# A change to a kernel

A Trainium2 kernel in raw Bass. Each change is traced through the code before it is run; then its result is given, and at the end why.

## The inputs

From the reference program:

~~~python
D_MODEL = 1024
BATCH = 1
SEQ = 256
DEPTH = 2
HEAD_DIM = 64
N_RET = 6
N_NSA = 6
N_KV = 2
HPG = N_NSA // N_KV
N_GM = 4
GM_DIM = 64
RET_W = N_RET * HEAD_DIM
NSA_W = N_NSA * HEAD_DIM
GM_W = N_GM * GM_DIM
MIX_W = RET_W + NSA_W + GM_W
RET_CHUNK = 128
CMP_LEN = 32
CMP_STRIDE = 16
SEL_BLOCK = 64
N_SEL = 16
WINDOW = 512
Q_BLOCK = 128
GM_CHUNK = 128
N_BUCKETS = 32
MAX_DISTANCE = 128
ROPE_THETA = 10000.0
D_FF = -(-8 * D_MODEL // (3 * 256)) * 256
SPLIT_SIZES = (RET_W, RET_W, RET_W, RET_W, NSA_W, 3 * 2 * N_KV * HEAD_DIM, 3 * N_NSA, 2 * GM_W)
IN_W = sum(SPLIT_SIZES)
EPS = 1e-6
BIG = 1e9
NEG = -1e30
N_EVEN = (DEPTH + 1) // 2
N_ODD = DEPTH // 2
HGRN_DIM = D_MODEL // 2
HGRN_HEAD_DIM = 128
HGRN_HEADS = HGRN_DIM // HGRN_HEAD_DIM
HGRN_CHUNK = 64
S5_DIM = D_MODEL - HGRN_DIM
S5_GROUP = 16
S5_GROUPS = S5_DIM // S5_GROUP
S5_STATE = 64
S5_DT_MIN = 1e-3
S5_DT_MAX = 1e-1
EVEN_IN = 4 * HGRN_DIM + S5_DIM
MLA_HEADS = 8
MLA_Q_RANK = 384
MLA_KV_RANK = 256
CONV_W = 3
def setup_inputs(seed=0):
    out = dict(first_inputs(seed))
    for name, value in second_inputs(seed + 1).items():
        if name != "x":
            out[name + "_2"] = value
    return out
def setup_inputs(seed=0):
    import zlib
    import numpy as np
    out = dict(_drawn_inputs(seed))
    spreads = {}
    factors = {'nsa_q_gain': 8.0,
     'nsa_k_gain': 8.0,
     'gm_b': 5.1,
     'norm_mix_g_2': 3.899,
     'norm_ffn_g_2': 3.883,
     'final_norm_g_2': 8.285,
     'hgrn_norm_g_2': 8.0,
     's5_a_re_2': 64.0,
     's5_a_im_2': 47.624,
     's5_log_dt_2': 50.2,
     's5_b_re_2': 64.0,
     's5_b_im_2': 64.0,
     's5_c_re_2': 64.0,
     's5_c_im_2': 64.0,
     's5_b_glu_2': 25.153,
     'mla_q_norm_g_2': 8.0,
     'mla_kv_norm_g_2': 8.0,
     'ffn_conv_b_2': 5.701}
    for name, (base, spread) in spreads.items():
        noise = np.random.default_rng([zlib.crc32(name.encode()), seed]).standard_normal(out[name].shape)
        drawn = base * np.exp(spread * noise) if base else spread * noise
        out[name] = __import__('jax').numpy.asarray(drawn.astype(out[name].dtype))
    for name, factor in factors.items():
        out[name] = (out[name] * factor).astype(out[name].dtype)
    return out
~~~

## The kernel

This version passes the check below. Parts that the changes do not touch are left out, as marked.

~~~python
from contextlib import ExitStack
import numpy as np
import concourse.bass as bass
from concourse import mybir
F32 = mybir.dt.float32
F32R = mybir.dt.float32r
I32 = mybir.dt.int32
ALU = mybir.AluOpType
ACT = mybir.ActivationFunctionType
AX_X = mybir.AxisListType.X
P = 128
T = 256
NT = T // P
D = 1024
KC = D // P
DEPTH = 2
HD = 64
NH = 6
HPG = 3
RET_W = NH * HD
IN_W = 3218
O_RQ, O_RK, O_RV, O_RG = 0, RET_W, 2 * RET_W, 3 * RET_W
O_NQ = 4 * RET_W
O_KV = O_NQ + RET_W
O_NG = O_KV + 768
O_GM = O_NG + 18
GM_W = 256
NCMP = 15
# ... lines 29 to 31 left out
FSTEP = 2
# ... lines 33 to 37 left out
NBUCKET = 32
LINE = 512
HG = 4
HC = 64
# ... lines 42 to 45 left out
MQ, MKV, MR, MN, MV = 384, 256, 64, 128, 128
# ... lines 47 to 53 left out
def shape_constants():
    f = np.float32
    p = np.arange(P)
    ident = np.eye(P, dtype=f)
    triu = (p[:, None] <= p[None, :]).astype(f)
    tri64 = np.concatenate([triu[:HC, :HC], triu[:HC, :HC]], 0)
    causal = np.zeros((P, T), f)
# ... lines 61 to 64 left out
    rope = np.stack([np.cos(ang), np.sin(ang)], 1).astype(f)
    rope = rope.reshape(NT, P, 2, half).transpose(1, 0, 2, 3)
# ... lines 67 to 69 left out
    decay = dec[:, :P, :].transpose(1, 0, 2).astype(f)
# ... lines 71 to 75 left out
    onehot = np.zeros((NBUCKET + 1, LINE), f)
# ... lines 77 to 79 left out
    cmask = (tok[:, None] >= cend[None]).astype(f).reshape(NT, P, NCMP).transpose(1, 0, 2)
    gmask = (((p // 16) % 2)[:, None] == np.arange(2)[None]).astype(f)
    freq = (f(10000.0) ** (-np.arange(0, MR, 2, dtype=f) / f(MR))).astype(f)
    return {
        "const_ident": ident, "const_triu": triu, "const_tri64": tri64, "const_causal": causal,
        "const_rope": rope, "const_decay": decay, "const_onehot": onehot, "const_cmask": cmask,
        "const_gmask": gmask, "const_freq": np.tile(freq[None], (P, 1)),
# ... lines 87 to 89 left out
        self.own, self.others = {}, {}
    def made(self, sem):
        self.own[sem.name] = self.own.get(sem.name, 0) + 1
        return self.own[sem.name]
    def next(self, sem, n=1):
        self.others[sem.name] = self.others.get(sem.name, 0) + n
        return self.others[sem.name]
# ... lines 97 to 99 left out
    def turn(self):
        return self.free[self.n % len(self.free)], self.n // len(self.free)
    def fill(self, name):
        self.at[name] = self.n
        self.n += 1
        return self.bank(name)
    def bank(self, name):
        return self.t[:, self.at[name] % len(self.full), :]
    def fills(self, name):
        return self.full[self.at[name] % len(self.full)], 1
    def filled(self, name):
        return self.full[self.at[name] % len(self.full)], self.at[name] // len(self.full) + 1
    def frees(self, name):
        return self.free[self.at[name] % len(self.free)], 1
    def freed(self, name):
        return self.free[self.at[name] % len(self.free)], self.at[name] // len(self.free) + 1
# ... lines 116 to 152 left out
def build(nc, a, out):
    ctx = ExitStack()
    with ctx:
        def sb(name, shape, dt=F32):
            return ctx.enter_context(nc.sbuf_tensor(name, shape, dt))
        def sem(name):
            return ctx.enter_context(nc.semaphore(name))
        bias_line = nc.dram_tensor("bias_line", [NH, P, LINE], F32, kind="Internal")
        x = sb("x", [P, NT, D])
        rows = sb("rows", [P, NT, D])
        hTh = sb("hTh", [P, KC, T], F32R)
        hTl = sb("hTl", [P, KC, T], F32R)
        NRAW, NPAIR, PIECE = 3, 3, 2048
        wraw = sb("wraw", [P, NRAW, PIECE])
        wpair = sb("wpair", [P, NPAIR, 2, PIECE], F32R)
        ident = sb("ident", [P, P])
        triu = sb("triu", [P, P])
        tri64 = sb("tri64", [P, HC])
        causal = sb("causal", [P, T])
        rope = sb("rope", [P, NT, 2, HD // 2])
        cmask = sb("cmask", [P, NT, NCMP])
        gmask = sb("gmask", [P, 2])
        freq = sb("freq", [P, MR // 2])
        NVEC = 97
        vecs = sb("vecs", [P, 3, NVEC])
# ... lines 178 to 183 stand in the diff
        sg = sb("sg", [P, 4, T])
        stage = sg[:].rearrange("p (b k) n -> p b (k n)", b=2)
        lbt = sb("lbt", [P, 16])
# ... lines 187 to 193 stand in the diff
                self.at = 0
            def __call__(self, pattern=None, n=0, rows=P, **dims):
                v = arena[0:rows, self.at:self.at + n]
                self.at += n
                assert self.at <= ARENA, self.at
# ... lines 199 to 201 left out
        decay = c1("p (h n) -> p h n", NH * T, h=NH)
        bias = c1("p (h n) -> p h n", NH * 3 * P, h=NH)
        peT = c1("p (j k) -> p j k", 2 * DEPTH * CMP_LEN, rows=HD, j=2 * DEPTH)
        gains = c1("p (l k d) -> p l k d", DEPTH * 4 * HD, l=DEPTH, k=4)
        gmws = c1("p (l g n) -> p l g n", DEPTH * 4 * P, l=DEPTH, g=4)
        cw2 = c1("p (j n) -> p j n", DEPTH * 2 * HD, rows=HD, j=2 * DEPTH)
# ... lines 208 to 216 left out
        onehot, line = blocks[0:NBUCKET + 1, 0:LINE], blocks[0:NH, LINE:2 * LINE]
# ... lines 218 to 224 left out
        vn = c1("p (t n) -> p t n", NT * GM_W, t=NT)
# ... lines 226 to 242 left out
        qTe = c2("p (h n) -> p h n", HG * T, h=HG)
# ... lines 244 to 261 left out
        zT = kk.rearrange("p t h n -> p (t h n)").rearrange("p (h n) -> p h n", h=4)
# ... lines 263 to 290 left out
        fg = c3(None, D)
        accum = ctx.enter_context(nc.psum_tensor("accum", [P, 4, COLS], F32))
        work = ctx.enter_context(nc.psum_tensor("work", [P, 4, COLS], F32))
        acc = Banks(accum, [sem(f"acc_full{i}") for i in range(4)], [sem(f"acc_free{i}") for i in range(4)])
        wk = Banks(work, [sem(f"work_full{i}") for i in range(4)], [sem(f"work_free{i}") for i in range(4)])
# ... lines 296 to 326 left out
        for g in range(5):
            if g in (2, 3):
                panel(("even", g), a["even_w_in_2"][0], D, (g * COLS, (g + 1) * COLS))
            else:
                for q in range(2):
                    c = g * COLS + q * T
                    piece((("even", g), q), a["even_w_in_2"][0][:, c:c + T].rearrange("(c p) n -> p c n", p=P), PIECE, c=KC)
        panel("glu", a["s5_w_glu_2"][0], SD, (0, SD))
        ODD_COLS = [(0, 512), (512, 704)]
        for g in range(2):
            panel(("out", 2, g), a["even_w_out_2"][0], D, OUT_COLS[g])
            panel(("out", 3, g), a["odd_w_out_2"][0], D, OUT_COLS[g])
            panel(("odd", g), a["odd_w_in_2"][0], D, ODD_COLS[g])
        for q in range(4):
# ... lines 341 to 347 stand in the diff
          head_sums head_scale nsa_rows nsa_turned blocks_ready blocks_read gelu_ready
          h1_ready kc_raw kc_rows kTc_ready scores_ready probs_ready probsT_ready pv_done
          cmp_scores cmp_exp cmp_probs cmp_turned gates_ready gm_rows silu_ready mixed
# ... lines 351 to 353 left out
          scanned states_ready s5_z glu_tanh z_gated
          odd_ready odd_rows odd_T qrope_rows qrope_T
# ... lines 356 to 365 stand in the diff
        vec(V_FFN, 16, a["ffn_norm"].rearrange("l (c p) -> (l c) p", p=P))
        vec(V_MIX2, 16, a["norm_mix_g_2"].rearrange("l (c p) -> (l c) p", p=P))
# ... lines 368 to 373 left out
        vec(V_GMB, 8, a["gm_b"].rearrange("l g p -> (l g) p"))
        vec(V_HG, 4, a["hgrn_norm_g_2"].rearrange("l (c p) -> (l c) p", p=P))
# ... lines 376 to 390 stand in the diff
        P2 += [(prm[:, 0, :], pview("s5_a_re_2")), (prm[:, 1, :], pview("s5_a_im_2"))]
        for g in range(2):
            P2.append((prm[64 * g:64 * g + 64, 2, :],
                       a["s5_log_dt_2"][0].rearrange("(i g) -> g i", g=2)[g].partition_broadcast(64)))
        block = ctx.enter_context(nc.Block())
        @block.tensor
        def _(pe):
            ln, own = Counts(), S["pe_chain"]
            mm = nc.tensor.matmul
            tr = nc.tensor.transpose
            def turn_rows(n, src, blocks):
                for t in range(NT):
                    for q in range(blocks // 4):
                        pe.wait_ge(*wk.turn())
                        b = wk.fill(("T", n, t, q))
                        for k in range(4):
                            c = (4 * q + k) * P
                            i = tr(b[:, k * P:(k + 1) * P], src[:, t, c:c + P], ident[:])
                        i.then_inc(*wk.fills(("T", n, t, q)))
# ... lines 410 to 420 left out
            def rows_by(name, width):
# ... lines 422 to 426 left out
                for u in range(KC // per):
                    pe.wait_ge(*W.parts((name, u)))
                    w = [m.rearrange("p (c n) -> p c n", c=per) for m in W.pair()]
                    for t in range(NT):
                        for k in range(per):
                            c = u * per + k
                            i = mm3(b[t][:, 0:width], hT_at(c, slice(t * P, (t + 1) * P)), [m[:, k, :] for m in w], c == 0, c == KC - 1)
                        if u == KC // per - 1:
                            i.then_inc(*acc.fills(name + (t,)))
                    if u < KC // per - 1:
                        piece_used(i)
# ... lines 438 to 445 stand in the diff
                    rows_by(("out", l, g), COLS)
            def ffn(n, tag):
                hT_of(n)
                y = []
                for q in range(4):
                    pe.wait_ge(*acc.turn())
                    y.append(acc.fill(("y", tag, q)))
                def gate_up(f):
# ... lines 454 to 456 left out
                    w = [m.rearrange("p (c h n) -> p c h n", c=KC, h=2) for m in W.pair()]
                    for h in range(2):
                        for c in range(KC):
                            i = mm3(b[:, h * T:(h + 1) * T], [m[:, c, h, :] for m in w], hT_at(c, slice(0, T)), c == 0, c == KC - 1)
                    i.then_inc(*wk.fills(("gu", tag, f)))
                    W.used(*wk.filled(("gu", tag, f)))
                def down(s):
# ... lines 464 to 473 stand in the diff
                                if f == FC - 1:
# ... lines 475 to 480 left out
                for s in range(NSTEP):
                    for f in range(FSTEP * s, FSTEP * s + FSTEP):
                        gate_up(f)
# ... lines 484 to 489 stand in the diff
                pe.wait_ge(*wk.turn())
                b = wk.fill(("vec", k))
                tr(b[:, 0:n], vraw[0:n, k, :], ident[0:n, 0:n]).then_inc(*wk.fills(("vec", k)))
            pe.wait_ge(*wk.turn())
            b = wk.fill(("pe",))
            tr(b[0:HD, 0:P], peraw, ident[:]).then_inc(*wk.fills(("pe",)))
            pe.wait_ge(*wk.turn())
            b = wk.fill(("line",))
            mm(b[0:NH, :], relb[:], onehot, start=True, stop=True).then_inc(*wk.fills(("line",)))
# ... lines 499 to 729 left out
            for n in range(NCH):
# ... lines 731 to 733 left out
                for h in range(HG):
                    dst = o[t][po:po + HC, h * P:(h + 1) * P]
# ... lines 736 to 740 left out
            for q in range(5):
                if q < 4:
                    for k in range(4):
                        pe.wait_ge(*wk.turn())
                        j = wk.n % 4
                        b = wk.fill(("bu", q, j))
# ... lines 747 to 752 stand in the diff
                    pe.wait_ge(*acc.turn())
                    b = acc.fill(("sy", q - 1))
                    for j in range(4):
                        r = slice(32 * j, 32 * j + 32)
                        mm(b[r, 0:T], cT[:, 0, q - 1, r], cz[:, j, :], start=True, stop=False)
                        mm(b[r, 0:T], cT[:, 1, q - 1, r], sz[:, j, :], start=False, stop=False)
                        mm(b[r, 0:T], cT[:, 1, q - 1, r], cw[:, j, :], start=False, stop=False)
                        i = mm(b[r, 0:T], cT[:, 2, q - 1, r], sw[:, j, :], start=False, stop=True)
                    i.then_inc(*acc.fills(("sy", q - 1)))
            pe.wait_ge(*W.load(("glu", 0)))
            w = W.plain().rearrange("p (c n) -> p c n", c=4)
            pe.wait_ge(S["s5_z"], ln.next(S["s5_z"], 4))
            for q in range(2):
                pe.wait_ge(*acc.turn())
                b = acc.fill(("glu", q))
                for k in range(2):
                    for c in range(4):
# ... lines 770 to 782 stand in the diff
            hT_of(("mix", 3))
            for g, (c0, c1_) in enumerate(ODD_COLS):
                rows_by(("odd", g), c1_ - c0)
            pe.wait_ge(S["odd_rows"], ln.next(S["odd_rows"]))
            for t in range(NT):
# ... lines 788 to 796 left out
                tr(b[:, 2 * P:3 * P], kr[:, t, :], ident[:]).then_inc(*wk.fills(("oT", t, 1)))
# ... lines 798 to 884 left out
        def _(act):
            ln, own = Counts(), S["act_chain"]
            fn = nc.scalar.activation
            def norm():
# ... lines 889 to 900 stand in the diff
                    act.wait_ge(*W.loaded(k))
                    if k >= NPAIR:
                        act.wait_ge(*W.emptied(k))
                    fn(W.pair(k)[0], W.source(k), ACT.Copy).then_inc(S["w_high"], 1)
                    highs[0] = k + 1
            def hT_high(n, t, q):
                act.wait_ge(*wk.freed(("T", n, t, q)))
                fn(hTh[:, 4 * q:4 * q + 4, t * P:(t + 1) * P], stage[:, q, :].rearrange("p (k n) -> p k n", k=4), ACT.Copy).then_inc(S["hT_high"], 1)
# ... lines 909 to 913 left out
            def mixed_high(l):
                for t in range(NT):
                    for q in range(2):
                        act.wait_ge(*wk.filled(("T", ("mixed", l), t, q)))
                        b = wk.bank(("T", ("mixed", l), t, q)).rearrange("p (k n) -> p k n", k=4)
                        fn(hTh[:, 4 * q:4 * q + 4, t * P:(t + 1) * P], b, ACT.Copy).then_inc(S["hT_high"], 1)
            def s5_steps(s):
                if s == 2:
                    act.wait_ge(S["s5_params_in"], 16 * len(P2))
# ... lines 923 to 934 left out
            def ffn(n, tag):
                normed_high(n)
                v = vecs[:, tag - 1, :] if tag >= 2 else None
                for s in range(NSTEP):
# ... lines 939 to 942 left out
                    for f in chunks:
# ... lines 944 to 949 left out
                        else:
                            fn(sg[:, f % 4, :], b[:, 0:T], ACT.Identity, scale=v[:, 44 + f:45 + f], bias=v[:, 66 + f:67 + f]).then_inc(S["conv_in"], 1)
# ... lines 952 to 955 left out
                    split_high(1)
                    for f in chunks:
                        act.wait_ge(*wk.freed(("gu", tag, f)))
                        if s >= 2:
                            act.wait_ge(S["down_done"], (NSTEP - 1) * tag + s - 1)
# ... lines 961 to 983 stand in the diff
                    for t in range(NT):
                        act.wait_ge(*acc.filled(("in", l, g, t)))
                        b = acc.bank(("in", l, g, t))
                        fn(proj[:, t, c0:c1_], b[:, 0:c1_ - c0], ACT.Copy).then_inc(*acc.frees(("in", l, g, t)))
                    if g < 5:
                        split_high(1)
                split_high(1)
                for t in range(NT):
                    for k, dst in enumerate((qTr, kTr)):
                        act.wait_ge(*wk.filled(("rT", l, t, k)))
                        b = wk.bank(("rT", l, t, k))
                        fn(dst[:, :, t * P:(t + 1) * P], b[:, 0:384].rearrange("p (b n) -> p b n", b=3), ACT.Copy).then_inc(*wk.frees(("rT", l, t, k)))
# ... lines 996 to 998 left out
                fn(gate.rearrange("p t h b -> p t (h b)"), proj[:, :, O_NG:O_GM], ACT.Tanh, scale=0.5).then_inc(S["gates_ready"], 1)
                act.wait_ge(S["gates_ready"], ln.made(S["gates_ready"]))
                for j in range(2):
                    act.wait_ge(*wk.filled(("aT", l, j)))
                    b = wk.bank(("aT", l, j))
                    fn(aT[:, j].rearrange("p g n -> p (g n)"), b[0:HD, :], ACT.Copy).then_inc(*wk.frees(("aT", l, j)))
# ... lines 1005 to 1059 left out
            for g in (1, 0, 2, 3, 4):
                if g < 4:
                    split_high(1)
                for q in range(2):
                    act.wait_ge(*acc.filled(("even", g, q)))
                    b = acc.bank(("even", g, q))
                    if g == 1:
                        fn(lf[:, 2 * q:2 * q + 2, :].rearrange("p h n -> p (h n)"), b, ACT.Tanh, scale=0.5).then_inc(*acc.frees(("even", g, q)))
                    elif g in (0, 4):
                        dst = qTe if g == 0 else uT
                        fn(dst[:, 2 * q:2 * q + 2, :].rearrange("p h n -> p (h n)"), b, ACT.Copy).then_inc(*acc.frees(("even", g, q)))
                    else:
                        fn(eg[:, q, (g - 2) * 512:(g - 1) * 512], b, ACT.Copy).then_inc(*acc.frees(("even", g, q)))
# ... lines 1073 to 1082 left out
            fn(bcum, bcum, ACT.Exp, scale=-1.0).then_inc(S["hg_exp"], 1)
# ... lines 1084 to 1086 left out
            for t in range(NT):
                act.wait_ge(*wk.filled(("kkT", t)))
                b = wk.bank(("kkT", t))
                fn(kk[:, t].rearrange("p h n -> p (h n)"), b, ACT.Copy).then_inc(*wk.frees(("kkT", t)))
# ... lines 1091 to 1096 stand in the diff
                act.wait_ge(S["s5_z"], ln.made(S["s5_z"]))
            for q in range(2):
                act.wait_ge(*acc.filled(("glu", q)))
                b = acc.bank(("glu", q))
                for k in range(2):
                    i = fn(qTe[:, 2 * q + k, :], b[:, k * T:(k + 1) * T], ACT.Tanh, scale=0.5, bias=small2[:, 8 + 2 * q + k:9 + 2 * q + k])
                    if k:
                        i.then_inc(*acc.frees(("glu", q)))
                        act.wait_ge(*acc.freed(("glu", q)))
                    else:
                        i.then_inc(own, 1)
# ... lines 1108 to 1119 stand in the diff
            act.wait_ge(S["pos_arg"], ln.next(S["pos_arg"]))
            act.dma_start(fg, a["final_norm_g_2"].partition_broadcast(P)).then_inc(S["mla_in"], 16)
            fn(mang[:, 1], mang[:, 0], ACT.Abs).then_inc(own, 1)
            act.wait_ge(own, ln.made(own))
            fn(mang[:, 2], mang[:, 1], ACT.Sin, scale=-1.0, bias=halfpi[:]).then_inc(own, 1)
# ... lines 1125 to 1129 left out
            for g, (c0, c1_) in enumerate(ODD_COLS):
                for t in range(NT):
                    act.wait_ge(*acc.filled(("odd", g, t)))
                    b = acc.bank(("odd", g, t))
                    fn(oin[:, t, c0:c1_], b[:, 0:c1_ - c0], ACT.Copy).then_inc(*acc.frees(("odd", g, t)))
            for q in range(4):
                act.wait_ge(*acc.filled(("qn", q)))
                b = acc.bank(("qn", q))
                fn(qnT[:, 2 * q:2 * q + 2, :].rearrange("p h n -> p (h n)"), b, ACT.Copy).then_inc(*acc.frees(("qn", q)))
                act.wait_ge(*acc.filled(("qr", q)))
                b = acc.bank(("qr", q))
                fn(qr[:, :, q * P:(q + 1) * P], b[:, 0:T].rearrange("p (t n) -> p t n", t=NT), ACT.Copy).then_inc(*acc.frees(("qr", q)))
# ... lines 1142 to 1154 left out
            for n in range(NT * MH + LAG):
# ... lines 1156 to 1161 left out
                if n >= LAG:
# ... lines 1163 to 1171 left out
                    fn(mpT[:, m % 4, 0:K], b[:, 0:K], ACT.Copy).then_inc(*wk.frees(("mpT", m)))
                if n in (6, 8, 10):
                    split_high(1)
            for t in range(NT):
                for q in range(2):
                    act.wait_ge(*acc.filled(("mo", t, q)))
                    b = acc.bank(("mo", t, q)).rearrange("p (k n) -> p k n", k=4)
                    fn(hTh[:, 4 * q:4 * q + 4, t * P:(t + 1) * P], b, ACT.Copy).then_inc(S["hT_high"], 1)
# ... lines 1180 to 1184 left out
        def _(pool):
            ln, own = Counts(), S["pool_chain"]
            tt, ts = nc.gpsimd.tensor_tensor, nc.gpsimd.tensor_scalar
# ... lines 1188 to 1191 left out
            nc.gpsimd.memset(relb[NBUCKET:NBUCKET + 1, :], NEG).then_inc(S["setup_ready"], 1)
            pool.wait_ge(S["setup_ready"], ln.made(S["setup_ready"]))
            def inverse_root(parts, c0, n, width, sem_):
                ts(rs[0:parts, c0:c0 + n], ss[0:parts, c0:c0 + n], 1.0 / width, EPS, ALU.mult, ALU.add).then_inc(own, 1)
# ... lines 1196 to 1204 stand in the diff
            def s5_tables():
                K = lambda k: prm[:, k, :]
# ... lines 1207 to 1212 left out
                ts(k1, th, 1.0 / TWO_PI, MAGIC, ALU.mult, ALU.add).then_inc(own, 1)
                pool.wait_ge(own, ln.made(own))
                ts(k1, k1, -MAGIC, None, ALU.add).then_inc(own, 1)
                pool.wait_ge(own, ln.made(own))
                for c in (CW1, CW2, CW3):
                    ts(k2, k1, -c, None, ALU.mult).then_inc(own, 1)
# ... lines 1219 to 1221 left out
                ts(th, th, PI_SAFE, -PI_SAFE, ALU.min, ALU.max).then_inc(S["s5_arg"], 1)
# ... lines 1223 to 1282 left out
                while n < T:
# ... lines 1284 to 1288 left out
                    tt(cosT[:, :, n:2 * n], A, B, ALU.subtract).then_inc(own, 1)
# ... lines 1290 to 1303 left out
                    ts(si, si, 2.0, None, ALU.mult).then_inc(own, 1)
                    pool.wait_ge(own, ln.made(own))
# ... lines 1306 to 1311 stand in the diff
                heads(24, 8, HD)
                heads(36, 12, HD)
                heads(32, 2, HD, NCMP)
                norm()
            s5_tables()
            norm()
# ... lines 1318 to 1329 left out
            norm()
            norm()
# ... lines 1332 to 1338 stand in the diff
            v = nc.vector
            tt, ts, stt = v.tensor_tensor, v.tensor_scalar, v.scalar_tensor_tensor
            def over(ap, n):
                return ap.unsqueeze(len(ap.shape)).to_broadcast(list(ap.shape) + [n])
# ... lines 1343 to 1346 left out
            def split_low(n):
                for k in range(lows[0], min(lows[0] + n, len(W.split))):
                    dve.wait_ge(S["w_high"], k + 1)
                    hi, lo = W.pair(k)
                    tt(lo, W.source(k), hi, ALU.subtract).then_inc(S["w_low"], 1)
                    lows[0] = k + 1
            def into_hT(n, gain):
                def low(t, q):
                    c = (slice(None), slice(4 * q, 4 * q + 4), slice(t * P, (t + 1) * P))
                    dve.wait_ge(S["hT_high"], ln.next(S["hT_high"]))
                    tt(hTl[c], stage[:, q, :].rearrange("p (k n) -> p k n", k=4), hTh[c], ALU.subtract).then_inc(S["hT_ready"], 1)
# ... lines 1358 to 1384 left out
                    dve.sem_inc(S["x_ready"], 1)
# ... lines 1386 to 1394 left out
                            dve.sem_inc(S["x_ready"], 1)
# ... lines 1396 to 1419 left out
            def rotate(src, cos, sin, heads, tmp):
# ... lines 1421 to 1426 left out
                tt(lo, tmp[0], tmp[1], ALU.subtract).then_inc(own, 1)
# ... lines 1428 to 1430 left out
            def combine(l, t):
# ... lines 1432 to 1436 left out
                dst = rows[:, t, RET_W:2 * RET_W].rearrange("p (h d) -> p h d", d=HD)
                for br in range(3):
                    dve.wait_ge(*acc.filled(("no", l, t, br)))
                    b = acc.bank(("no", l, t, br))[:, 0:RET_W].rearrange("p (h d) -> p h d", d=HD)
                    o = dst if br == 0 else osum[:, t, :].rearrange("p (h d) -> p h d", d=HD)
                    tt(o, b, over(gate[:, t, :, br], HD), ALU.mult).then_inc(*acc.frees(("no", l, t, br)))
                    dve.wait_ge(*acc.freed(("no", l, t, br)))
                    if br:
# ... lines 1445 to 1450 stand in the diff
                v.tensor_copy(vecs[:, k, 0:n], b[:, 0:n]).then_inc(*wk.frees(("vec", k)))
                dve.wait_ge(*wk.freed(("vec", k)))
            dve.wait_ge(*wk.filled(("pe",)))
# ... lines 1454 to 1461 stand in the diff
            tt(lbt[:, 0:4], l0, lbt[:, 8:12], ALU.subtract).then_inc(own, 1)
            dve.wait_ge(own, ln.made(own))
            tt(lbt[:, 4:8], l1, lbt[:, 8:12], ALU.subtract).then_inc(S["lb_arg"], 1)
# ... lines 1465 to 1472 left out
            ts(lbt[:, 12:16], lbt[:, 8:12], -0.5, 0.5, ALU.mult, ALU.add).then_inc(own, 1)
            dve.wait_ge(own, ln.made(own))
            tt(lbt[:, 8:12], lbt[:, 8:12], lbt[:, 12:16], ALU.add).then_inc(own, 1)
            dve.wait_ge(own, ln.made(own))
            split_low(NPAIR - 1)
# ... lines 1478 to 1483 stand in the diff
                split_low(6)
                dve.wait_ge(*acc.freed(("in", l, 5, NT - 1)))
# ... lines 1486 to 1500 left out
                for t in range(NT):
                    qv = qn[:, t, :].rearrange("p (q g d) -> p g q d", q=HPG, g=2)
                    src = proj[:, t, O_NQ:O_KV].rearrange("p (g q d) -> p g q d", q=HPG, g=2)
                    tt(qv, src, over(rs[:, 4 + t * NH:4 + (t + 1) * NH].rearrange("p (g q) -> p g q", g=2), HD), ALU.mult).then_inc(own, 1)
# ... lines 1505 to 1529 left out
                for j in range(2):
                    for g in range(2):
                        src = aT[:, j, g, :]
# ... lines 1533 to 1598 left out
                for n in range(NT * NH):
# ... lines 1600 to 1609 left out
                    if n == 1:
                        dve.wait_ge(*acc.filled(("gm", l)))
                        g_ = acc.bank(("gm", l)).rearrange("p (g t n) -> p g t n", g=4, t=NT)
                        for g in range(4):
                            dst = rows[:, :, 2 * RET_W + g * HD:2 * RET_W + (g + 1) * HD]
# ... lines 1615 to 1734 left out
            for q in range(4):
# ... lines 1736 to 1752 left out
                tt(C, C, E_, ALU.subtract).then_inc(own, 1)
                made = [ln.made(own) for _ in range(2)]
                for m, w, z in ((0, A, B), (1, C, E_)):
                    dve.wait_ge(own, made[m])
                    for j in range(4):
# ... lines 1758 to 1784 stand in the diff
            v.tensor_copy(mst[:, 48:50], posi[:]).then_inc(own, 1)
            dve.wait_ge(own, ln.made(own))
            for t in range(NT):
                ts(mang[:, 0, t, :], freq[:], mst[:, 48 + t:49 + t], None, ALU.mult).then_inc(own, 1)
                dve.wait_ge(own, ln.made(own))
            ts(mang[:, 1], mang[:, 0], 1.0 / TWO_PI, MAGIC, ALU.mult, ALU.add).then_inc(own, 1)
            dve.wait_ge(own, ln.made(own))
            ts(mang[:, 1], mang[:, 1], -MAGIC, None, ALU.add).then_inc(own, 1)
            dve.wait_ge(own, ln.made(own))
            for c in (CW1, CW2, CW3):
                stt(mang[:, 0], mang[:, 1], -c, mang[:, 0], ALU.mult, ALU.add).then_inc(own, 1)
                dve.wait_ge(own, ln.made(own))
            ts(mang[:, 0], mang[:, 0], PI_SAFE, -PI_SAFE, ALU.min, ALU.max).then_inc(S["pos_arg"], 1)
# ... lines 1798 to 1839 left out
            for n in range(NT * MH + 1):
                if n < NT * MH:
# ... lines 1842 to 1847 left out
                    stt(s_, b, MQK ** -0.5, causal[:, T - K:T], ALU.mult, ALU.add).then_inc(*wk.frees(("ms", n)))
                    dve.wait_ge(*wk.freed(("ms", n)))
                    v.tensor_reduce(mst[:, n:n + 1], s_, AX_X, ALU.max, negate=True).then_inc(S["m_scores"], 1)
                if n >= 1:
# ... lines 1852 to 1856 left out
                    ts(mp[:, m % 4, 0:K], mp[:, m % 4, 0:K], mst[:, 32 + m:33 + m], None, ALU.mult).then_inc(S["m_norm"], 1)
                if n in (6, 8, 10):
                    split_low(1)
            for t in range(NT):
                for q in range(2):
                    c = (slice(None), slice(4 * q, 4 * q + 4), slice(t * P, (t + 1) * P))
                    b = acc.bank(("mo", t, q)).rearrange("p (k n) -> p k n", k=4)
                    dve.wait_ge(S["hT_high"], ln.next(S["hT_high"]))
                    tt(hTl[c], b, hTh[c], ALU.subtract).then_inc(*acc.frees(("mo", t, q)))
# ... lines 1866 to 1876 stand in the diff
            sp.dma_start(x[:], xv).then_inc(S["x_in"], 16)
            for k, (name, slot, _, _) in enumerate(W.pieces):
# ... lines 1879 to 1881 left out
                for dst, src in loads:
                    sp.dma_start(dst(wraw[:, slot, 0:n]), src).then_inc(W.landed[slot], 16)
            ov = out.rearrange("b (t p) d -> p (b t) d", p=P)
            for t in range(NT):
                sp.wait_ge(S["out_rows"], t + 1)
                sp.dma_start(ov[:, t, :], rows[:, t, :]).then_inc(S["stored"], 16)
# ... lines 1888 to 1909 left out
~~~

## The check

Each version is built for the chip and then run in the instruction-level simulator with its race detector on. The run must end, and the outputs must be finite and agree with the reference within bounds. A version can fail by a data race, a semaphore race, a deadlock, NaN or inf, wrong values, a read of memory that it has not written, or a refusal by the build. The simulator fills memory that was never written with NaN and refuses most reads of bytes that still belong to an earlier tile.

## Change 1, to the kernel above

~~~diff
--- before.py
+++ after.py
@@ -178,6 +178,7 @@
         V_ATTN, V_FFN, V_MIX2, V_FFN2, V_MQ, V_MKV, V_GLU, V_SD, V_LB, V_GMB, V_HG = 0, 16, 32, 48, 64, 67, 69, 73, 77, 85, 93
         relb = sb("relb", [NBUCKET + 1, NH])
         mhalf = sb("mhalf", [P, 64])
+        diag = sb("diag", [P, NT, P])
         halfpi = sb("halfpi", [P, 1])
         ss = sb("ss", [P, 64])
         rs = sb("rs", [P, 64])
@@ -187,7 +188,7 @@
         posi = sb("posi", [P, NT], I32)
         hidh = sb("hidh", [P, 4, T], F32R)
         hidl = sb("hidl", [P, 4, T], F32R)
-        ARENA = 22144
+        ARENA = 21888
         arena = sb("arena", [P, ARENA])
         class Carve:
             def __init__(self):
@@ -341,7 +342,7 @@
             panel(("uq", q), a["mla_w_uq_2"][0], MQ, (q * 384, (q + 1) * 384))
         for q in range(2):
             panel(("ukv", q), a["mla_w_ukv_2"][0], MKV, (q * 1024, (q + 1) * 1024))
-        names = """x_in params_in setup_ready vec_ready consts2_in s5_params_in line_ready line_out bias_in mla_in
+        names = """x_in ident_in params_in tables_in setup_ready vec_ready consts2_in s5_params_in line_ready line_out bias_in mla_in
           pe_chain act_chain dve_chain pool_chain
           x_ready norm_sums norm_scale normed hT_high hT_ready w_high w_low piece_used
           proj_ready rotated turned_ret decayed ret_mixed
@@ -356,10 +357,10 @@
           m_scores m_probs m_norm m_probsT m_pv pos_ready pos_arg pos_trig out_rows stored""".split()
         S = {n: sem(n) for n in names}
         W = Weights(wraw, wpair, [sem(f"raw_in{i}") for i in range(NRAW)], S["w_low"], man)
-        P1 = [(ident[:], a["const_ident"]), (triu[:], a["const_triu"]), (tri64[:], a["const_tri64"]),
-              (causal[:], a["const_causal"]), (rope[:], a["const_rope"]), (cmask[:], a["const_cmask"]),
-              (gmask[:], a["const_gmask"]), (freq[:], a["const_freq"]),
-              (onehot, a["const_onehot"]), (relb[0:NBUCKET, :], a["rel_bias"])]
+        P1 = [(onehot, a["const_onehot"]), (relb[0:NBUCKET, :], a["rel_bias"])]
+        TABLES = [(rope[:], a["const_rope"]),
+                  (triu[:], a["const_triu"]), (tri64[:], a["const_tri64"]), (causal[:], a["const_causal"]), (cmask[:], a["const_cmask"]),
+                  (gmask[:], a["const_gmask"]), (freq[:], a["const_freq"])]
         def vec(at, n, src, slot=0):
             P1.append((vraw[at:at + n, slot, :], src))
         vec(V_ATTN, 16, a["attn_norm"].rearrange("l (c p) -> (l c) p", p=P))
@@ -376,15 +377,15 @@
         for l in range(DEPTH):
             vec(0, 66, a["ffn_conv_w_2"][l].rearrange("w (c p) -> (w c) p", p=P), 1 + l)
             vec(66, 22, a["ffn_conv_b_2"][l:l + 1].rearrange("l (c p) -> (l c) p", p=P), 1 + l)
-        peraw = rows[:, 0, 0:HD]
+        peraw = vn[:, 0, 0:HD]
         P1.append((peraw, a["cmp_pe"].rearrange("l j k d -> (l j k) d")))
-        P1.append((gains[:, :, 0, :].rearrange("p l d -> p l d"), a["nsa_q_gain"].partition_broadcast(P)))
+        TABLES.append((gains[:, :, 0, :].rearrange("p l d -> p l d"), a["nsa_q_gain"].partition_broadcast(P)))
         for l in range(DEPTH):
-            P1.append((gains[:, l, 1:4, :], a["nsa_k_gain"][l].partition_broadcast(P)))
-            P1.append((gmws[:, l, :, :], a["gm_ws"][l].rearrange("g t s -> t g s")))
-            P1.append((cw2[:, 2 * l:2 * l + 2, :], a["cmp_w2"][l].rearrange("j d h -> d j h")))
-        P1.append((decay, a["const_decay"]))
-        P1.append((posi[:], a["positions_2"].rearrange("b (t p) -> p (b t)", p=P)))
+            TABLES.append((gains[:, l, 1:4, :], a["nsa_k_gain"][l].partition_broadcast(P)))
+            TABLES.append((gmws[:, l, :, :], a["gm_ws"][l].rearrange("g t s -> t g s")))
+            TABLES.append((cw2[:, 2 * l:2 * l + 2, :], a["cmp_w2"][l].rearrange("j d h -> d j h")))
+        TABLES.append((decay, a["const_decay"]))
+        TABLES.append((posi[:], a["positions_2"].rearrange("b (t p) -> p (b t)", p=P)))
         pview = lambda n: a[n][0].rearrange("(i g) p -> (g p) i", g=2)
         P2 = [(braw[r], a[n][0].rearrange("(i g) p h -> (g p) i h", g=2)) for r, n in enumerate(("s5_b_re_2", "s5_b_im_2"))]
         P2 += [(craw[r], a[n][0].rearrange("(i g) h p -> (g h) i p", i=4)) for r, n in enumerate(("s5_c_re_2", "s5_c_im_2"))]
@@ -438,8 +439,15 @@
                     else:
                         W.used(*acc.filled(name + (NT - 1,)))
             def hT_of(n):
-                pe.wait_ge(S["normed"], ln.next(S["normed"]))
-                turn_rows(n, rows, KC)
+                for t in range(NT):
+                    pe.wait_ge(S["normed"], ln.next(S["normed"]))
+                    for q in range(KC // 4):
+                        pe.wait_ge(*wk.turn())
+                        b = wk.fill(("T", n, t, q))
+                        for k in range(4):
+                            c = (4 * q + k) * P
+                            i = mm(b[:, k * P:(k + 1) * P], x[:, t, c:c + P], diag[:, t, :], start=True, stop=True)
+                        i.then_inc(*wk.fills(("T", n, t, q)))
                 pe.wait_ge(S["hT_ready"], ln.next(S["hT_ready"], 4))
             def out_product(l):
                 for g in range(2):
@@ -464,10 +472,10 @@
                     pe.wait_ge(*W.parts(("dn", tag, s)))
                     w = [m.rearrange("p (c n) -> p c n", c=FSTEP) for m in W.pair()]
                     pe.wait_ge(S["hid_ready"], ln.next(S["hid_ready"], FSTEP))
-                    for k in range(FSTEP):
-                        f = FSTEP * s + k
-                        for t in range(NT):
-                            x_ = slice(t * P, (t + 1) * P)
+                    for t in range(NT):
+                        x_ = slice(t * P, (t + 1) * P)
+                        for k in range(FSTEP):
+                            f = FSTEP * s + k
                             for h in range(2):
                                 i = mm3(y[2 * t + h], (hidh[:, f % 4, x_], hidl[:, f % 4, x_]), [m[:, k, h * COLS:(h + 1) * COLS] for m in w],
                                         f == 0, f == FC - 1)
@@ -484,6 +492,7 @@
                     if s >= 1:
                         down(s - 1)
                 down(NSTEP - 1)
+            pe.wait_ge(S["ident_in"], 16)
             pe.wait_ge(S["params_in"], 16 * len(P1))
             pe.wait_ge(S["setup_ready"], ln.next(S["setup_ready"]))
             for k, n in enumerate((NVEC, 88, 88)):
@@ -747,6 +756,14 @@
                         r = slice(32 * j, 32 * j + 32)
                         mm(b[:, 0:T], bbT[r, 0, q, :], uT[r, q, :], start=True, stop=True, tile_position=(32 * j, 0))
                         mm(b[:, T:2 * T], bbT[r, 1, q, :], uT[r, q, :], start=True, stop=True, tile_position=(32 * j, 0)).then_inc(*wk.fills(("bu", q, j)))
+                if q == 2:
+                    pe.wait_ge(S["mixed"], ln.next(S["mixed"]))
+                    for t in range(NT):
+                        pe.wait_ge(*wk.turn())
+                        b = wk.fill(("eT", t))
+                        for h in range(HG):
+                            i = tr(b[:, h * P:(h + 1) * P], rows[:, t, h * P:(h + 1) * P], ident[:])
+                        i.then_inc(*wk.fills(("eT", t)))
                 if q:
                     cz, sz, cw, sw = turns[(q - 1) % 2]
                     pe.wait_ge(S["states_ready"], ln.next(S["states_ready"]))
@@ -770,13 +787,6 @@
                         i = mm(b[:, k * T:(k + 1) * T], w[:, c, (2 * q + k) * P:(2 * q + k + 1) * P], zT[:, c, :], start=(c == 0), stop=(c == 3))
                 i.then_inc(*acc.fills(("glu", q)))
             W.release(*acc.filled(("glu", 1)))
-            pe.wait_ge(S["mixed"], ln.next(S["mixed"]))
-            for t in range(NT):
-                pe.wait_ge(*wk.turn())
-                b = wk.fill(("eT", t))
-                for h in range(HG):
-                    i = tr(b[:, h * P:(h + 1) * P], rows[:, t, h * P:(h + 1) * P], ident[:])
-                i.then_inc(*wk.fills(("eT", t)))
             pe.wait_ge(S["hT_ready"], ln.next(S["hT_ready"], 4))
             out_product(2)
             ffn(("ffn", 2), 2)
@@ -889,12 +899,6 @@
                 for t in range(NT):
                     act.wait_ge(S["x_ready"], ln.next(S["x_ready"]))
                     fn(rows[:, t, :], x[:, t, :], ACT.Square, accum_out=ss[:, t:t + 1]).then_inc(S["norm_sums"], 1)
-                    act.wait_ge(S["norm_sums"], ln.made(S["norm_sums"]))
-                act.wait_ge(S["norm_scale"], ln.next(S["norm_scale"]))
-                fn(rows[:, 0, :], x[:, 0, :], ACT.Copy, scale=rs[:, 0:1]).then_inc(own, 1)
-                act.wait_ge(own, ln.made(own))
-                fn(rows[:, 1, :], x[:, 1, :], ACT.Copy, scale=rs[:, 1:2]).then_inc(S["normed"], 1)
-                act.wait_ge(S["normed"], ln.made(S["normed"]))
             highs = [0]
             def split_high(n):
                 for k in range(highs[0], min(highs[0] + n, len(W.split))):
@@ -961,23 +965,29 @@
                         fn(hidh[:, f % 4, :], sg[:, f % 4, :], ACT.Copy).then_inc(S["hid_high"], 1)
                     if s:
                         split_high(1)
+            act.dma_start(ident[:], a["const_ident"]).then_inc(S["ident_in"], 16)
             for dst, src in P1:
                 act.dma_start(dst, src, allow_slow_non_contiguous=True).then_inc(S["params_in"], 16)
+            for dst, src in TABLES:
+                act.dma_start(dst, src, allow_slow_non_contiguous=True).then_inc(S["tables_in"], 16)
+            norm()
+            split_high(NPAIR - 1)
             act.wait_ge(*wk.filled(("line",)))
             b = wk.bank(("line",))
             fn(line, b[0:NH, :], ACT.Copy).then_inc(*wk.frees(("line",)))
             act.wait_ge(*wk.freed(("line",)))
             act.dma_start(bias_line.ap(), line.unsqueeze(1).to_broadcast([NH, P, LINE])).then_inc(S["line_out"], 16)
-            act.wait_ge(S["line_out"], 16)
-            for h in range(NH):
-                act.dma_start(bias[:, h, :], bass.AP(bias_line, h * P * LINE + P - 1, [[LINE - 1, P], [1, 3 * P]])).then_inc(S["bias_in"], 16)
-            split_high(NPAIR - 1)
             act.wait_ge(S["lb_arg"], ln.next(S["lb_arg"]))
             fn(lbt[:, 0:8], lbt[:, 0:8], ACT.Exp).then_inc(S["lb_exp"], 1)
             act.wait_ge(S["lb_exp"], ln.made(S["lb_exp"]))
             for l in range(DEPTH):
-                norm()
+                if l:
+                    norm()
                 normed_high(("mix", l))
+                if l == 0:
+                    act.wait_ge(S["line_out"], 16)
+                    for h in range(NH):
+                        act.dma_start(bias[:, h, :], bass.AP(bias_line, h * P * LINE + P - 1, [[LINE - 1, P], [1, 3 * P]])).then_inc(S["bias_in"], 16)
                 for g, (c0, c1_) in enumerate(IN_COLS):
                     if g < 5:
                         split_high(1)
@@ -1091,6 +1101,9 @@
             act.wait_ge(*acc.freed(("even", 3, 1)))
             fn(eg[:, :, 512:1024], eg[:, :, 512:1024], ACT.Silu).then_inc(S["silu_ready"], 1)
             act.wait_ge(S["silu_ready"], ln.made(S["silu_ready"]))
+            for t in range(NT):
+                act.wait_ge(*wk.freed(("eT", t)))
+                fn(hTh[:, 0:4, t * P:(t + 1) * P], stage[:, t, :].rearrange("p (k n) -> p k n", k=4), ACT.Copy).then_inc(S["hT_high"], 1)
             for q in range(4):
                 act.wait_ge(*acc.freed(("sy", q)))
                 fn(zT[:, q, :], uT[:, q, :], ACT.Gelu_apprx_tanh).then_inc(S["s5_z"], 1)
@@ -1108,12 +1121,9 @@
                         act.wait_ge(own, ln.made(own))
                 act.sem_inc(S["glu_tanh"], 1)
             split_high(1)
-            for t in range(NT):
-                act.wait_ge(*wk.freed(("eT", t)))
-                fn(hTh[:, 0:4, t * P:(t + 1) * P], stage[:, t, :].rearrange("p (k n) -> p k n", k=4), ACT.Copy).then_inc(S["hT_high"], 1)
             for q in range(2):
                 act.wait_ge(S["z_gated"], ln.next(S["z_gated"]))
-                fn(hTh[:, 4 + 2 * q:6 + 2 * q, :], zT[:, 2 * q:2 * q + 2, :], ACT.Copy).then_inc(S["hT_high"], 1)
+                fn(hTh[:, 4 + 2 * q:6 + 2 * q, :], zT[:, 2 * q:2 * q + 2, :], ACT.Copy, scale=0.5).then_inc(S["hT_high"], 1)
             split_high(3)
             norm()
             ffn(("ffn", 2), 2)
@@ -1196,9 +1206,12 @@
                 pool.wait_ge(own, ln.made(own))
                 tt(rs[0:parts, c0:c0 + n], rs[0:parts, c0:c0 + n], mhalf[0:parts, 0:n], ALU.pow).then_inc(sem_, 1)
                 pool.wait_ge(sem_, ln.made(sem_))
-            def norm():
-                pool.wait_ge(S["norm_sums"], ln.next(S["norm_sums"], 2))
-                inverse_root(P, 0, NT, D, S["norm_scale"])
+            def norm(last=False):
+                for t in range(NT):
+                    pool.wait_ge(S["norm_sums"], ln.next(S["norm_sums"]))
+                    inverse_root(P, t, 1, D, S["norm_scale"])
+                    if not last:
+                        ts(diag[:, t, :], ident[:], rs[:, t:t + 1], None, ALU.mult).then_inc(S["normed"], 1)
             def heads(c0, n, width, parts=P):
                 pool.wait_ge(S["head_sums"], ln.next(S["head_sums"]))
                 inverse_root(parts, c0, n, width, S["head_scale"])
@@ -1306,6 +1319,7 @@
                     tt(co, k1, k2, ALU.subtract).then_inc(own, 1)
                     pool.wait_ge(own, ln.made(own))
                     n *= 2
+            pool.wait_ge(S["ident_in"], 16)
             for l in range(DEPTH):
                 norm()
                 heads(4, 20, HD)
@@ -1332,7 +1346,7 @@
             heads(4, 2, MQ)
             heads(6, 2, MKV)
             norm()
-            norm()
+            norm(last=True)
         @block.vector
         def _(dve):
             ln, own = Counts(), S["dve_chain"]
@@ -1445,6 +1459,8 @@
                         to = S["mixed"] if t and br == 2 else own
                         tt(dst, dst, o, ALU.add).then_inc(to, 1)
                         dve.wait_ge(to, ln.made(to))
+            dve.wait_ge(S["x_in"], 16)
+            dve.sem_inc(S["x_ready"], NT)
             for k, n in enumerate((NVEC, 88, 88)):
                 dve.wait_ge(*wk.filled(("vec", k)))
                 b = wk.bank(("vec", k))
@@ -1454,8 +1470,6 @@
             b = wk.bank(("pe",))
             v.tensor_copy(peT[:].rearrange("p j k -> p (j k)"), b[0:HD, 0:P]).then_inc(*wk.frees(("pe",)))
             dve.wait_ge(*wk.freed(("pe",)))
-            dve.wait_ge(S["x_in"], 16)
-            dve.sem_inc(S["x_ready"], 2)
             l0, l1 = vecs[:, 0, V_LB:V_LB + 4], vecs[:, 0, V_LB + 4:V_LB + 8]
             tt(lbt[:, 8:12], l0, l1, ALU.max).then_inc(own, 1)
             dve.wait_ge(own, ln.made(own))
@@ -1478,6 +1492,8 @@
             for l in range(DEPTH):
                 into_hT(("mix", l), V_ATTN + KC * l)
                 split_low(5)
+                if l == 0:
+                    dve.wait_ge(S["tables_in"], 16 * len(TABLES))
                 dve.wait_ge(*acc.freed(("in", l, 1, NT - 1)))
                 rotate(proj[:, :, 0:2 * RET_W].rearrange("p t (h d) -> p t h d", d=HD), rope[:, :, 0, :], rope[:, :, 1, :], 2 * NH, rtmp)
                 dve.sem_inc(S["rotated"], 1)
@@ -1758,27 +1774,27 @@
                         f = mag[:, 4 * q + j:4 * q + j + 1].to_broadcast([P, T])
                         i = v.tensor_tensor_scan(z[:, j, :], f, w[:, j, :], 0.0, ALU.mult, ALU.add)
                 i.then_inc(S["scanned"], 1)
+                if q == 2:
+                    for t in range(NT):
+                        dve.wait_ge(*wk.filled(("eT", t)))
+                        b = wk.bank(("eT", t)).rearrange("p (k n) -> p k n", k=4)
+                        tt(stage[:, t, :].rearrange("p (k n) -> p k n", k=4), b, over(vecs[:, 0, V_HG:V_HG + 4], P), ALU.mult).then_inc(*wk.frees(("eT", t)))
+                if q == 3:
+                    for t in range(NT):
+                        c = (slice(None), slice(0, 4), slice(t * P, (t + 1) * P))
+                        dve.wait_ge(S["hT_high"], ln.next(S["hT_high"]))
+                        tt(hTl[c], stage[:, t, :].rearrange("p (k n) -> p k n", k=4), hTh[c], ALU.subtract).then_inc(S["hT_ready"], 1)
+                        dve.wait_ge(S["hT_ready"], ln.made(S["hT_ready"]))
             s5_rows(2)
             s5_rows(3)
-            for t in range(NT):
-                dve.wait_ge(*wk.filled(("eT", t)))
-                b = wk.bank(("eT", t)).rearrange("p (k n) -> p k n", k=4)
-                tt(stage[:, t, :].rearrange("p (k n) -> p k n", k=4), b, over(vecs[:, 0, V_HG:V_HG + 4], P), ALU.mult).then_inc(*wk.frees(("eT", t)))
-            for t in range(NT):
-                c = (slice(None), slice(0, 4), slice(t * P, (t + 1) * P))
-                dve.wait_ge(S["hT_high"], ln.next(S["hT_high"]))
-                tt(hTl[c], stage[:, t, :].rearrange("p (k n) -> p k n", k=4), hTh[c], ALU.subtract).then_inc(S["hT_ready"], 1)
-                dve.wait_ge(S["hT_ready"], ln.made(S["hT_ready"]))
             for q in range(2):
                 dve.wait_ge(S["glu_tanh"], ln.next(S["glu_tanh"]))
                 h = slice(2 * q, 2 * q + 2)
-                ts(qTe[:, h], qTe[:, h], 0.5, 0.5, ALU.mult, ALU.add).then_inc(own, 1)
-                dve.wait_ge(own, ln.made(own))
-                tt(zT[:, h], zT[:, h], qTe[:, h], ALU.mult).then_inc(S["z_gated"], 1)
+                stt(zT[:, h], qTe[:, h], 1.0, zT[:, h], ALU.add, ALU.mult).then_inc(S["z_gated"], 1)
             for q in range(2):
                 h, c = slice(2 * q, 2 * q + 2), slice(4 + 2 * q, 6 + 2 * q)
                 dve.wait_ge(S["hT_high"], ln.next(S["hT_high"]))
-                tt(hTl[:, c, :], zT[:, h], hTh[:, c, :], ALU.subtract).then_inc(S["hT_ready"], 1)
+                stt(hTl[:, c, :], zT[:, h], 0.5, hTh[:, c, :], ALU.mult, ALU.subtract).then_inc(S["hT_ready"], 1)
                 dve.wait_ge(S["hT_ready"], ln.made(S["hT_ready"]))
             split_low(4)
             add_mix(2)
@@ -1866,11 +1882,10 @@
             split_low(3)
             add_mix(3)
             ffn(("ffn", 3), 3, V_FFN2 + KC)
-            dve.wait_ge(S["normed"], ln.next(S["normed"], 9))
             dve.wait_ge(S["mla_in"], 16)
             for t in range(NT):
-                tt(rows[:, t, :], rows[:, t, :], fg, ALU.mult).then_inc(S["out_rows"], 1)
-                dve.wait_ge(S["out_rows"], ln.made(S["out_rows"]))
+                dve.wait_ge(S["norm_scale"], NT * 2 * 2 * DEPTH + t + 1)
+                stt(rows[:, t, :], x[:, t, :], rs[:, t:t + 1], fg, ALU.mult, ALU.mult).then_inc(S["out_rows"], 1)
         @block.sync
         def _(sp):
             xv = a["x"].rearrange("b (t p) d -> p (b t) d", p=P)
~~~

### Trace

**Step 1. Inventory.**
- `diag` [128, 2, 128] is added (256 words per partition); `ARENA` goes from 22144 to 21888, also 256 words.
- New semaphores `ident_in` and `tables_in`. `P1` is split; `ident` and `TABLES` get their own counts. `peraw` moves from `rows` to `vn`.
- `hT_of`: per `t`, matmuls of `x` by `diag` into `work` banks, two `normed` waits per norm.
- `down`: the `t` loop is now outside `k`. PE gains an `ident_in` wait.
- PE: the `mixed` wait and the `eT` transposes move from after the GLU product to `q == 2`.
- ACT `norm`: scaled copies and waits removed; first `norm()` and `split_high(2)` come earlier; bias loads move after `normed_high`. The `eT` high copies move ahead of the gelus. Gated copy gets `scale=0.5`.
- Pool `norm`: one token tile at a time, writes `diag`, increments `normed`.
- DVE: `x_ready` earlier; `tables_in` wait; `eT` work moves into `q == 2` and `q == 3`; gating becomes one `stt`; final output uses `x`, `rs`, `fg`.

**Step 2. Space.** The added `diag` and the smaller arena cancel exactly. The arena's highest mark is set by lines left out, so `assert self.at <= ARENA` cannot be checked here.

**Step 3. Scaled transpose.** Is the product right? With `lhsT = x[:, t, c:c+P]` and `rhs = diag[:, t, :]`, the output at (d, token) is `x[token, d] * rs[token]`. Each 128-column result starts its own group and the four share one bank in disjoint columns. The Trainium skill's page on PSUM says that `first_mm` clears bits, not data, so the finished columns survive.

**Step 4. Norm counts.** Pool runs 9 norms, each with two `norm_scale` increments; 8 of them give two `normed` increments, 16 in all. PE calls `hT_of` 8 times with two waits each, also 16. The final DVE wait is `NT * 2 * 2 * DEPTH + t + 1` = 17, then 18, which are the last norm's two increments. `norm_sums` rises once per Square and Pool takes it one at a time.

Can the Square's junk in `rows` meet a later writer? Square → `norm_sums` → Pool → `normed` → PE → `wk` fill → DVE is a full chain. The last `stt` writes `rows[:, t]` after `norm_scale`, which follows that tile's Square. Rewriting `diag` in the next norm follows PE's reads through the fills, DVE and `x_ready`. `ident_in` is waited on by Pool before the first `diag` write.

**Step 5. Startup.** DVE waits for `x_in`, gives `x_ready` = 2, then copies the three vector banks. ACT squares, splits two pieces, then copies `line`. PE's fifth fill, `line`, needs the first vector bank freed, which DVE does. DVE waits for the lower-bound exponential, which ACT issues before `normed_high`. No cycle appears. ACT waits for `line_out` before its first `proj` write. `tables_in` precedes `rotate`, and so precedes `rotated`. Where `vraw` lies is left out, as is any reader of a table before that wait.

**Step 6. `down`.** Each `y` bank still sees f in ascending order, with `f == 0` first and `f == FC - 1` last. The last instruction is still t=1, k=1, h=1, so a completion attached to the final `i` keeps its meaning.

**Step 7. S5 banks.** Let the S5 fills begin at bank m. Rounds q=0,1,2 use m..m+3, `eT` takes m and m+1, and q=3 begins at m+2. `j = wk.n % 4` follows the bank, and the four fills still cover every j. PE's `eT` fills need `bu` 2 freed by DVE; DVE then reads `eT` after the q=2 scan and frees both. The line that increments `mixed` for this layer is left out.

`hTh[:, 0:4]` is overwritten after `wk.freed(("eT", t))`, which follows PE's earlier projections, since matmuls complete in program order. `hT_high` and `hT_ready` still rise two and two, and PE takes 4.

**Step 8. Gate arithmetic.** `(tanh + 1) * z`, then 0.5 on both `hTh` and the `hTl` subtraction, equals `z * (0.5 tanh + 0.5)`. The numbers agree.

**Step 9. What did the removed `eT` waits order?** Before the change, PE ran GLU q=0, GLU q=1, then `eT`. DVE waited for `wk.filled(("eT", t))` before its gate loop. That wait also proved GLU q=1 complete. Now the fills come before both GLU products, so that proof is gone.

The gate loop, q=0: `dve.wait_ge(S["glu_tanh"], ...)`, then `stt(zT[:, h], qTe[:, h], 1.0, zT[:, h], ALU.add, ALU.mult)` with `h` = 0:2. It overwrites `zT[:, 0:2]` in place.

The PE product for q=1 reads `zT[:, c, :]` for c = 0, 1, 2, 3, for both k. So it reads `zT[:, 0]` and `zT[:, 1]`.

**Step 10. Does anything else order these?** `act.sem_inc(S["glu_tanh"], 1)` stands inside ACT's q loop. For q=0 it follows only `acc.filled(("glu", 0))`, raised by the last matmul of q=0. DVE's other waits before the `stt`, among them the four `s5_rows`, the `eT` fills and two `hT_high` values, all precede GLU. ACT's `acc.freed(("glu", 0))` is ACT's own increment. The gate loop has no `acc.filled(("glu", 1))` wait. `W.release` orders the weight slot and carries nothing to the DVE queue before this write. The write is unordered with the read.

The overlap is also likely in time. GLU q=1 is eight matmuls of 256 columns on fp32 data, while ACT needs two tanh instructions of 256 elements after q=0. The old extra `ts` and its wait on DVE are gone as well. Gate q=1 follows `acc.filled(("glu", 1))` through `glu_tanh`, so only the first half is exposed.

**Step 11. Forecast.** The certain fault is the write of `zT[:, 0:2]` by DVE against PE's reads in GLU q=1. No semaphore orders them on any schedule, so the race detector should report it. Wrong values would be its consequence. The unseen `mixed` increment, `vraw` placement and arena mark are lesser risks.

Verdict before the run: it fails with a data race (chance of passing: 5 in 100).

### Result

The version failed with a data race.

~~~text
RaceCondition: Single-core race (core 0)
WRITE(arena) without proper synchronization with prior op READ(arena) which is PE instruction #4740, but this WRITE is only synchronized with PE instructions through #4735.
Prior Instruction I-5333 :  PE Matmult out=[dt.float32@accum_set+1792:[[2048, 128], [1, 256]]] in=[dt.float32@arena_set+16384:[[21888, 128], [1, 256]], dt.float32@wraw_set+384:[[6144, 128], [1, 128]]] start_tensor_calc=True stop_tensor_calc=False tile_size=(128, 128) tile_position=(0, 0) 
Current Instruction I-12381 : DVE TensorScalarPtr wait:S[glu_tanh]>=1 out=[dt.float32@arena_set+16384:[[21888, 128], [1, 512]]] in=[dt.float32@arena_set+10240:[[21888, 128], [1, 512]], 1, dt.float32@arena_set+16384:[[21888, 128], [1, 512]]] op0=AluOpType.add reverse0=False op1=AluOpType.mult reverse1=False apply_transpose=False is_tensor_scalar_addr=False is_scalar_tensor_tensor=True is_tensor_tensor_scan=False negate_second_output=False  update:S[z_gated]++1
~~~

## Trying a fix

Steps 9 and 10 found this. PE #4740 is GLU q=1, k=1, c=0 (wraw+384, accum+1792), reading `zT[:, 0]` at arena+16384; #4735 ends q=0. The DVE gate overwrites `zT[:, 0:2]`. It needs `acc.filled(("glu", 1))` before its first write.

~~~diff
--- before.py
+++ after.py
@@ -1788,4 +1788,5 @@
             s5_rows(2)
             s5_rows(3)
+            dve.wait_ge(*acc.filled(("glu", 1)))
             for q in range(2):
                 dve.wait_ge(S["glu_tanh"], ln.next(S["glu_tanh"]))
~~~

The fill rises on the last GLU q=1 matmul, and matmuls complete in order, so every read of `zT` precedes both gate writes. No count changes: a wait adds no increment, and a later fill of that bank follows the counted one on PE. GLU q=1 needs nothing that DVE issues after this wait, so no cycle appears. A second fault later in the MLA layer or the final output could still have been hidden. Chance of passing: 86 in 100.

The patched version passed the check.

The race detector found nothing further in the patched version, which was not run on a chip. The patch cures the fault: the first gate now follows the last reader of `zT[:, 0:2]`. It gives up only the overlap of that gate with GLU q=1; ACT's copy of the gated values already stood behind ACT's own wait for `acc.filled(("glu", 1))`. Gate q=1 was already ordered through `glu_tanh`, so no other gate line needs mending. The early `eT` work stays.

## Why change 1 failed

The rule that decides the case comes from the code and the message: a write on one engine over bytes that another engine still has to read must be ordered, by a wait or a chain of waits, after the last of those reads. Before the change, the `eT` transposes stood behind both GLU products on PE, so DVE's `wk.filled(("eT", t))` waits protected the gate without naming GLU.

A chip could be harmed too (not run): the Trainium skill's architecture page calls unsynchronised concurrent access to the same memory a real hazard, and q=1 could multiply gated values.

The trace in hindsight. The forecast was right, and steps 9 and 10 decided it. The recount agrees: 2 * 128 = 22144 - 21888 = 256 words, eight matmuls per GLU half, final waits 17 and 18. Steps 2, 5 and 7 left the arena mark, `vraw` placement, table readers and the `mixed` increment open because those lines are left out; the patched version's pass settles them for the simulator. Step 10's statement that the accesses likely overlap in time stays an estimate, since nothing was timed.

To carry over. When a producer's work is moved earlier in its engine's queue, list what the consumer's wait on it also proved complete, and check every later write that relied on it, here of `zT`, against the last read of those bytes, here a matmul.
